# A change to a kernel

A Trainium2 kernel in raw Bass. Each change is traced through the code before it is run; then its result is given, and at the end why.

## The inputs

From the reference program:

~~~python
D_MODEL = 1024
BATCH = 1
SEQ = 256
DEPTH = 1
GRID_W = 64
CTX_LEN = 256
HEAD_DIM = 64
A_HEADS = 4
R_HEADS = 4
R_DK = 64
R_DV = 128
A_QK = A_HEADS * 2 * HEAD_DIM
A_V = A_HEADS * 2 * HEAD_DIM
R_QK = R_HEADS * R_DK
R_V = R_HEADS * R_DV
D_IN = 2 * A_QK + A_V + 2 * R_QK + 2 * R_V
D_MIX = A_V + R_V
Q_BLOCK = 128
RET_CHUNK = 128
ROPE_BASE = 10000.0
N_EXPERTS = 64
N_GROUPS = 8
TOPK_GROUPS = 4
TOP_K = 8
D_EXPERT = D_MODEL // 4
D_SHARED = D_MODEL // 4
ROUTED_SCALE = 2.5
MOE_BLOCK = 128
NORM_EPS = 1e-6
DEPTH_2 = 2
CHUNK = 64
N_EVEN = (DEPTH_2 + 1) // 2
N_ODD = DEPTH_2 // 2
DEEPNORM_ALPHA = (2.0 * DEPTH_2) ** 0.25
DEEPNORM_BETA = (8.0 * DEPTH_2) ** -0.25
D_FF = 2816
N_SUB = 3
LN_EPS = 1e-5
RMS_EPS = 1e-6
NEG_INF = -1e30
A_HEADS_2 = 8
A_HEAD_DIM = 64
A_WIDTH = A_HEADS_2 * A_HEAD_DIM
IDX_HEADS = 8
IDX_DIM = 64
TOPK_MAX = 256
SPARSE_Q_BLOCK = 32
B_HEADS = 4
B_HEAD_DIM = 128
B_WIDTH = B_HEADS * B_HEAD_DIM
CONV_K = 4
EVEN_IN = sum(EVEN_SIZES)
C_HEADS = 16
def setup_inputs(seed=0):
    out = dict(first_inputs(seed))
    for name, value in second_inputs(seed + 1).items():
        if name != "x":
            out[name + "_2"] = value
    return out
def setup_inputs(seed=0):
    import zlib
    import numpy as np
    out = dict(_drawn_inputs(seed))
    spreads = {}
    factors = {'lambda_k1': 8.0,
     'lambda_q2': 8.0,
     'mod_b_2': 3.779,
     'gdn_a_log_2': 8.0,
     'gdn_dt_bias_2': 2.959,
     'gdn_norm_g_2': 8.0,
     'mla_q_norm_g_2': 8.0,
     'mla_kv_norm_g_2': 8.0}
    for name, (base, spread) in spreads.items():
        noise = np.random.default_rng([zlib.crc32(name.encode()), seed]).standard_normal(out[name].shape)
        drawn = base * np.exp(spread * noise) if base else spread * noise
        out[name] = __import__('jax').numpy.asarray(drawn.astype(out[name].dtype))
    for name, factor in factors.items():
        out[name] = (out[name] * factor).astype(out[name].dtype)
    return out
~~~

## The kernel

This version passes the check below. Parts that the changes do not touch are left out, as marked.

~~~python
import math
from contextlib import ExitStack
import numpy as np
import concourse.bass as bass
from concourse import mybir
P = 128
D = 1024
KT = D // P
T = 256
TT = T // P
HALF = 256
N_EXP = 64
# ... lines 13 to 31 left out
DOWN_KT = (8, 8, 6)
# ... lines 33 to 47 left out
def step_order():
# ... lines 49 to 52 left out
    for k in kinds:
# ... lines 54 to 58 left out
        else:
            steps.append(("quad" if k == "q" else "pair", rank[k]))
            rank[k] += 4 if k == "q" else 2
    return steps
STEPS = step_order()
N_STEPS = len(STEPS)
# ... lines 65 to 68 left out
def cap_of(rank):
    if rank >= min(r for kind, r in STEPS if kind == "quad"):
        return CAP
    return 4 * CAP if ("second", rank - rank % 2) in STEPS else 2 * CAP
def step_blocks(step):
    kind, r = step
    if kind == "quad":
# ... lines 76 to 88 left out
def shape_constants():
# ... lines 90 to 95 left out
    axis, half, f = d // 32, (d % 32) // 16, d % 16
# ... lines 97 to 100 left out
    for q in range(P):
        if half[q] == 0:
# ... lines 103 to 138 left out
    before = np.concatenate([(kt * P + p)[:, None] < tok[None, :] for kt in range(2)], axis=1).astype(np.float32)
# ... lines 140 to 148 left out
    for step in STEPS[2:]:
        if step[0] == "over":
            blocks = [2 * step[1] + g // 2 for g in range(4)]
            want += [-1.0] * 4
            low += blocks
            off += [2 * CAP * i + CAP * (g % 2) for g, i in enumerate(blocks)]
        else:
            want += [r for r, _ in step_blocks(step)]
            low += [-NOWHERE] * 4
            off += [o for _, o in step_blocks(step)]
# ... lines 159 to 162 left out
def build(nc, A, out, h2_rows, moe_rows):
# ... lines 164 to 169 left out
    with ctx:
# ... lines 171 to 203 left out
        PS = ctx.enter_context(nc.psum_tensor("ps", [P, 8, 512], F32))
# ... lines 205 to 227 left out
        uses = {}
        def take(name, bank, full=None, free=None):
# ... lines 230 to 247 left out
        def plan(name, bank, full=None, free=None):
# ... lines 249 to 324 left out
        plan("moe_tab", 7, full=("table_full", N_TABLES), free=("posted", N_TABLES))
# ... lines 326 to 334 left out
        OVER_AT = [i for i in range(N_STEPS) if STEPS[i][0] == "over"]
        LOADED = [i for i in range(N_STEPS) if STEPS[i][0] in ("pair", "quad")]
        RUNS = {i: [j for j in (i, i + 1) if j == i or STEPS[j:j + 1] == [("second", STEPS[i][1])]] for i in LOADED}
        NEED = []
        for i in range(N_STEPS + 1):
            for at, part in ((i, "up"), (i - 1, "down")):
                if at in LOADED:
                    n_exp = 4 if STEPS[at][0] == "quad" else 2
                    NEED += [(at, part, x) for x in (range(n_exp) if part == "up" else range(n_exp // 2))]
        CELL = {part: n for n, part in enumerate(NEED)}
# ... lines 345 to 359 left out
        def up_cells(at):
            return range(4 if STEPS[at][0] == "quad" else 2)
# ... lines 362 to 368 left out
        def plan_units(tag, n, gate, up, down):
# ... lines 370 to 373 left out
            for e in range(n):
# ... lines 375 to 379 left out
                else:
                    for m, name in enumerate(("gate", "up")):
# ... lines 382 to 385 left out
            for p, bank in enumerate((4, 6, 4)):
# ... lines 387 to 426 left out
        hyb_turn = [hyb_slots[:n].count(kind) + 1 for n, kind in enumerate(hyb_slots)]
# ... lines 428 to 432 left out
        for n, kind in enumerate(hyb_slots):
# ... lines 434 to 485 left out
        for n, w in enumerate([256, 256, 160]):
# ... lines 487 to 511 left out
        def wait(eng, pair):
            eng.wait_ge(S(pair[0]), pair[1])
# ... lines 514 to 671 left out
        ROOT = {n: k + 1 for k, n in enumerate(["first", "heads_a", "heads_r", "second", "third", "ln0", "l2_q", "l2_k", "delta", "ln1", "ln2", "ln3", "latent", "ln4", "ln5"])}
        block = ctx.enter_context(nc.Block())
        @block.sync
        def _(sp):
# ... lines 676 to 692 left out
            def base(n, *free):
# ... lines 694 to 700 left out
                if part == "up":
                    half, pair = divmod(x, len(up_cells(at)) // 2)
                    cols = slice(half * SLOT, (half + 1) * SLOT)
# ... lines 704 to 706 left out
                rank = STEPS[at][1] + 2 * pair
# ... lines 708 to 762 left out
        def _(pe):
# ... lines 764 to 773 left out
            def occupy(bank, n):
                for _ in range(n):
                    mm(PS[:, bank, 0:T], IDN, K0[:, 0:T], start=True, stop=True)
# ... lines 777 to 925 left out
            def head_spread(names, sel, row, ready):
                wait(pe, ready)
                for n, name in enumerate(names):
# ... lines 929 to 960 left out
            def project_out(tag, k, norm=None, halves=((0, KT),), between=None, first=None):
                for a, z in halves:
                    if tag == "wout":
                        occupy(3, 4)
# ... lines 965 to 988 left out
            def squares_sum(name, k, spare):
                b = open_bank(name)
                for kt in range(KT):
                    if kt == KT - 2:
                        occupy(spare, 3)
# ... lines 994 to 998 left out
            occupy(3, 5)
# ... lines 1000 to 1003 left out
            for kt in range(KT):
                for n, (a, _) in enumerate(GROUPS):
                    if kt == a:
                        occupy(3, (4, 2, 2, 3)[n])
# ... lines 1008 to 1012 left out
            for n in range(4):
                b = open_bank(f"h2t{n}")
                tt, half = n // 2, n % 2
                for q in range(4):
                    last = nc.tensor.transpose(b[:, q * P:(q + 1) * P], U_IN[:, 4 * half + q, tt * P:(tt + 1) * P], IDN)
                full(last, f"h2t{n}")
            def shared_up(g, name):
                b = open_bank(name)
                for m in range(2):
                    for kt in range(KT):
                        last = mm(b[:, m * T:(m + 1) * T], SH_UP[:, kt, g, m * P:(m + 1) * P], U_IN[:, kt, :],
                                  start=kt == 0, stop=kt == KT - 1)
                full(last, name)
            pe.wait_ge(S("shared_up_in"), 16)
            shared_up(0, "sh_gate")
            pe.wait_ge(S("routed"), MASKED)
            b = open_bank("rank")
            for kt in range(TT):
                mm(b[:, 128:192], ONES, ROUTE_X[:, kt, :], start=kt == 0, stop=kt == 1)
            mm(b[:, 0:64], BEFORE[:, 0, 0:P], ROUTE_X[:, 0, :], start=True, stop=True)
            mm(b[:, 64:128], BEFORE[:, 0, P:2 * P], ROUTE_X[:, 0, :], start=True, stop=False)
            full(mm(b[:, 64:128], BEFORE[:, 1, P:2 * P], ROUTE_X[:, 1, :], start=False, stop=True), "rank")
            def by_expert(b, q, src):
                for tt in range(TT):
                    last = nc.tensor.transpose(b[0:N_EXP, q * T + tt * P:q * T + (tt + 1) * P], src[:, tt, :], IDN)
                return last
            pe.wait_ge(S("routed"), WEIGHED)
            b = open_bank("ov_d")
            by_expert(b, 0, ROUTE_D)
            full(by_expert(b, 1, ROUTE_W), "ov_d")
            shared_up(1, "sh_up")
            pe.wait_ge(S("routed"), RANKED)
            full(by_expert(open_bank("ov_p"), 0, ROUTE_G), "ov_p")
            def table(k):
                pe.wait_ge(S("onehot"), k + 1)
                for a in range(2):
                    i = 2 * k + a
                    dw = DW_F[:, i] if i < 2 else DW_S[:, i - 2]
                    for tt in range(TT):
                        for g in range(4):
                            last = mm(TAB[32 * g:32 * g + 32, i, :], OH[k % 2][:, 8 * a + 4 * tt + g, :], dw[:, tt, g, :],
                                      start=tt == 0, stop=tt == 1)
                last.then_inc(S("table_full"), 1)
            b = open_bank("ov_c")
            table(0)
            pe.wait_ge(S("routed"), SORTED_)
            mm(b[0:1, 192:256], C_OWN, E_PERM, start=True, stop=True)
            full(mm(b[0:N_EXP, 128:129], O_UNDER, E_NOV, start=True, stop=True), "ov_c")
            def shared_down(kt):
                b = open_bank(f"sh_y{kt // 2}") if kt % 2 == 0 else PS[:, uses[f"sh_y{kt // 2}"].bank]
                for m in range(2):
                    last = mm(b[:, (kt % 2) * T:(kt % 2 + 1) * T], SH_DOWN[:, m, kt * P:(kt + 1) * P], HID[:, 0, m, :],
                              start=m == 0, stop=m == 1)
                return last
            pe.wait_ge(S("hidden_ready"), 1)
            pe.wait_ge(S("shared_down_in"), 16)
            for kt in range(4):
                shared_down(kt)
            pe.wait_ge(S("routed"), CHOSEN)
            for name, q in (("sel_p", 2), ("sel_d", 0), ("sel_w", 1)):
                b = open_bank(name)
                if name == "sel_p":
                    mm(b[:, 2 * SORTED:2 * SORTED + N_BLOCKS], C_EROW, E_SELB, start=True, stop=True)
                else:
                    wait(pe, uses["ov_d"].free)
                for tt in range(TT):
                    tok = lambda a: OV_T[:, a, tt * P:(tt + 1) * P]
                    c = tt * SORTED
                    if name == "sel_p":
                        mm(b[:, c:c + SORTED], tok(2), SEL, start=True, stop=False)
                        last = mm(b[:, c:c + SORTED], tok(3), SEL_T, start=False, stop=True)
                    else:
                        mm(b[:, c:c + SORTED], tok(q), SEL, start=True, stop=False)
                        last = mm(b[:, c:c + SORTED], tok(q), SEL_T, start=False, stop=True)
                full(last, name)
            for kt in range(4, KT):
                last = shared_down(kt)
            last.then_inc(S("units_down"), 1)
            for name in ("sel_d", "sel_w"):
                wait(pe, uses[name].free)
            pe.wait_ge(S("posted"), 1)
            table(1)
            def gather_in(i):
                bs = [open_bank(f"mx{i}{x}") for x in "ab"]
                pe.wait_ge(S(f"rows_in{i % LOOKAHEAD}"), 16 * (i // LOOKAHEAD + 1))
                for k in range(KT):
# ... lines 1099 to 1104 stand in the diff
                    wait(pe, uses[f"mx{i}{x}"].free)
                kind = STEPS[i][0]
# ... lines 1107 to 1112 stand in the diff
                        ws = [w[:, half * SLOT:(half + 1) * SLOT] for w in OVER_UP]
                    else:
                        n = len(up_cells(at)) // 2
                        parts = [(at, "up", n * half + x) for x in range(n)]
                        for part in parts:
                            wait(pe, cell_in(CELL[part]))
                        ws = [cell(*part)[:, e, :] for part in parts for e in range(2)]
                    ws = [w.rearrange("p (k n) -> p k n", k=KT // 2) for w in ws]
                    z = P // len(ws)
                    for k in range(KT // 2):
                        for e, w in enumerate(ws):
                            last = mm(b[z * e:z * e + z, :], xt[:, 2 * half + k // 2, k % 2, z * e:z * e + z], w[:, k, :],
                                      start=half == 0 and k == 0, stop=half == 1 and k == KT // 2 - 1)
                    if half == 0:
                        last.then_inc(S("half_read"), 1)
                full(last, f"mg{i}")
            def hidden_turn(i):
                b = open_bank(f"mh{i}")
                wait(pe, uses[f"mg{i}"].free)
                h = HID[:, i % 2, 0, :].rearrange("p (n m) -> p m n", m=2)
                for m in range(2):
                    last = nc.tensor.transpose(b[:, m * P:(m + 1) * P], h[:, m, :], IDN)
                full(last, f"mh{i}")
            def down(i):
                bs = [open_bank(f"my{i}{y}") for y in "ab"]
                wait(pe, uses[f"mh{i}"].free)
                kind = STEPS[i][0]
                if kind == "over":
                    pe.wait_ge(S("over_down"), 32 * (OVER_AT.index(i) + 1))
                    ws = OVER_DOWN
                else:
                    at = i - 1 if kind == "second" else i
                    parts = [(at, "down", x) for x in range(2 if kind == "quad" else 1)]
                    for part in parts:
                        wait(pe, cell_in(CELL[part]))
                    ws = [cell(*part)[:, e, :] for part in parts for e in range(2)]
                w = [x.rearrange("p (m n) -> p m n", m=2) for x in ws]
                z = P // len(w)
                ht = HID[:, i % 2, 1, :].rearrange("p (m n) -> p m n", m=2)
                for y in range(2):
                    for m in range(2):
                        for e in range(len(w)):
                            last = mm(bs[y][z * e:z * e + z, :], ht[:, m, z * e:z * e + z],
                                      w[e][:, m, y * 512:(y + 1) * 512], start=m == 0, stop=m == 1)
                    full(last, f"my{i}{'ab'[y]}")
            gather_in(0)
            for i in range(N_STEPS):
                gate_up(i)
                if i:
                    hidden_turn(i - 1)
                if i + 1 < N_STEPS:
                    gather_in(i + 1)
                if i:
                    down(i - 1)
                for k in (2 + 2 * i, 3 + 2 * i):
                    if k < N_TABLES:
                        if k % 2 == 0:
                            pe.wait_ge(S("posted"), k)
                        table(k)
            hidden_turn(N_STEPS - 1)
            down(N_STEPS - 1)
            pe.wait_ge(S("routed"), SELECTED)
            def add_kept(n, i):
                for y in "ab":
                    wait(pe, uses[f"my{i}{y}"].free)
                for kt in (2 * n, 2 * n + 1):
                    mm(y_of(kt), YB[i % 4][:, kt * P:(kt + 1) * P], KEPT_AT[KEPT.index(i)],
                       start=i == KEPT[0] and kt % 2 == 0, stop=False)
            for n in (3, 0):
                open_bank(f"moe_r{n}")
                for i in KEPT[:-1]:
                    add_kept(n, i)
            for n in (1, 2):
                open_bank(f"moe_r{n}")
                for i in KEPT:
                    add_kept(n, i)
            for n in (3, 0):
                add_kept(n, KEPT[-1])
            wait(pe, back_in(7))
            for k in range(2):
# ... lines 1193 to 1202 left out
            occupy(2, 5)
            pe.wait_ge(S("rinv"), ROOT["third"])
            spread_row("third_row", STAT)
            occupy(2, 4)
            def fast(banks, w, sums, turned, src, k0, half, sums_at, first=True, last=True):
                x, y = (PS[:, b, :] for b in banks)
                at = lambda z, r: z[:, r * P:(r + 1) * P]
                block = lambda i, j: w[:, j * half:(j + 1) * half, i * P:(i + 1) * P]
                tok = lambda j, t: src[:, k0 + j * half:k0 + (j + 1) * half, t * P:(t + 1) * P]
# ... lines 1212 to 1215 left out
                for n, (dst, a, b) in enumerate(terms):
                    if n == 3:
                        pe.wait_ge(S("sums_ready"), sums_at)
                    for kt in range(half):
                        ins = mm(dst, a[:, kt, :], b[:, kt, :], start=first and n < 2 and kt == 0,
                                 stop=last and n > 4 and kt == half - 1)
                return ins
            def units(tag, phase, norm):
# ... lines 1224 to 1238 left out
                def up(e):
                    for m, name in enumerate(("gate", "up")):
# ... lines 1241 to 1247 left out
                def down(p, c):
# ... lines 1249 to 1257 left out
                    if p < 3:
# ... lines 1259 to 1261 left out
                        half = DOWN_KT[c] // 2
                        ins = fast((a, a + 1), w, down_sums(i)[:, :, 0:half], down_t(c)[:, :, 0:half], HIDA, k0, half,
# ... lines 1264 to 1279 left out
            def layer_norm(tag, k, ytag):
                b = open_bank(f"{tag}_sum")
                c = open_bank(f"{tag}_sq")
                for n, bank in enumerate((b, c)):
# ... lines 1284 to 1296 left out
                if tag != "ln5":
                    wait(pe, uses[f"{tag}_shift"].free)
                    occupy(0, 2)
                pe.wait_ge(S("recip"), ROOT[tag])
                spread_row(f"{tag}_rinv", STAT)
                if tag != "ln5":
                    occupy(0, 4)
            def u_ready(phase, kt):
                for n, (a, _) in enumerate(GROUPS):
# ... lines 1306 to 1331 left out
            def pair_up(names, L0, phase):
# ... lines 1333 to 1337 left out
                for kt in range(KT):
                    u_ready(phase, kt)
                    for n, b in enumerate(banks):
# ... lines 1341 to 1413 left out
            def delta_beside(h):
                if h in (0, 1):
                    hyb_product(BZ_AT + 1, (h,))
                if h == 2:
                    for n, name in enumerate(("l2_q", "l2_k")):
# ... lines 1419 to 1472 left out
            for n in range(2):
                if n == 0:
                    occupy(2, 4)
# ... lines 1476 to 1480 left out
            occupy(2, 9)
# ... lines 1482 to 1584 left out
            occupy(6, 8)
# ... lines 1586 to 1595 left out
            occupy(6, 5)
# ... lines 1597 to 1602 left out
            occupy(6, 9)
# ... lines 1604 to 1651 left out
        def _(act):
# ... lines 1653 to 1761 left out
            for n in range(4):
                tt, half = n // 2, n % 2
                b = full(f"h2t{n}")
                for kt in range(4):
                    dst = H2T[:, tt, :].rearrange("p (l k h) -> p k h l", l=8, k=8)[:, 4 * half + kt]
# ... lines 1767 to 1774 left out
            for c, name in enumerate(("sel_d", "sel_w")):
# ... lines 1776 to 1856 left out
            for n, kind in enumerate(hyb_slots[:BZ_AT]):
# ... lines 1858 to 1916 left out
            def delta_beside(h):
# ... lines 1918 to 1928 left out
                if h == 2:
                    for n, name in enumerate(("l2_q", "l2_k")):
# ... lines 1931 to 1993 left out
            for n, (a, z) in enumerate(LAST_GROUPS):
# ... lines 1995 to 2094 left out
        def _(dve):
# ... lines 2096 to 2185 left out
            def mod_item(key, row, *outs):
# ... lines 2187 to 2189 left out
                for h, dst in enumerate(outs):
# ... lines 2191 to 2335 left out
            for n, (a, z) in enumerate(GROUPS):
# ... lines 2337 to 2383 left out
            for tt in range(TT):
                for c, src in enumerate((ROUTE_D, ROUTE_W)):
# ... lines 2386 to 2478 left out
            def select_kept():
                for g in range(T // CAP):
                    ins = ts_(TOKENS[:, CAP * g:CAP * g + CAP], C_SLOT, CAP * g - 1.0, AD)
                for j, i in enumerate(KEPT):
# ... lines 2483 to 2525 left out
            def weight_sums(w, dst):
                half = w.shape[-2] // 2
                block = lambda i, j: w[..., j * half:(j + 1) * half, i * P:(i + 1) * P]
# ... lines 2529 to 2561 left out
            def turn(tag, c, src, dst):
                half = src.shape[1] // 2
                tok = lambda j, t: src[:, j * half:(j + 1) * half, t * P:(t + 1) * P]
                d = lambda n: dst[:, n, 0:half, :]
# ... lines 2566 to 2649 left out
            def new_input(k, src, rinv, mean=None):
                bias = mean is not None
                row = full(rinv)[:, 0:T]
                for n, (a, z) in enumerate(GROUPS):
# ... lines 2654 to 2670 left out
            def layer_norm(k, tag, ytag):
# ... lines 2672 to 2702 left out
                for n, src in enumerate((AXS, SQ)):
# ... lines 2704 to 2726 left out
                else:
# ... lines 2728 to 2730 left out
                    for n, (a, z) in enumerate(LAST_GROUPS):
# ... lines 2732 to 2823 left out
            def delta_beside(h):
                if h == 2:
                    dve.wait_ge(S("dec_exp"), 1)
                    link(tt_(DEC, DEC, over(KCH[:, 7, :], 8), M))
                    for n, name in enumerate(("l2_q", "l2_k")):
# ... lines 2829 to 2949 left out
            for n, name in enumerate(("gs_a", "gs_b")):
# ... lines 2951 to 3020 left out
def layouts(inputs):
# ... lines 3022 to 3060 left out
    for n, (c0, width) in enumerate([(0, 256), (256, 256), (512, 160)]):
# ... lines 3062 to 3085 left out
~~~

## The check

Each version is built for the chip and then run in the instruction-level simulator with its race detector on. The run must end, and the outputs must be finite and agree with the reference within bounds. A version can fail by a data race, a semaphore race, a deadlock, NaN or inf, wrong values, a read of memory that it has not written, or a refusal by the build. The simulator fills memory that was never written with NaN and refuses most reads of bytes that still belong to an earlier tile.

## Change 1, to the kernel above

~~~diff
--- before.py
+++ after.py
@@ -1099,6 +1099,7 @@
                     last = nc.tensor.transpose(bs[k // 4][:, (k % 4) * P:(k % 4 + 1) * P], XG[i % LOOKAHEAD][:, k * P:(k + 1) * P], IDN)
                     if k % 4 == 3:
                         full(last, f"mx{i}{'ab'[k // 4]}")
+            QUAD_FILL = dict(zip([i for i, step in enumerate(STEPS) if step[0] == "quad"], (18, 16, 6, 12)))
             def gate_up(i):
                 b = open_bank(f"mg{i}")
                 for x in "ab":
@@ -1107,6 +1108,8 @@
                 at = i - 1 if kind == "second" else i
                 xt = XGT[i % 2]
                 for half in range(2):
+                    if half == 1 and i in QUAD_FILL:
+                        occupy(7, QUAD_FILL[i])
                     if kind == "over":
                         if half == 0:
                             pe.wait_ge(S("over_up"), 32 * (OVER_AT.index(i) + 1))
~~~

### Trace

1. Hunk one adds `QUAD_FILL`, a Python dict built with `gather_in` and `gate_up`: it maps the indices of "quad" steps to 18, 16, 6, 12. Hunk two, inside `for half in range(2)`, calls `occupy(7, QUAD_FILL[i])` when `half == 1` and `i` is a key. `occupy` writes `PS[:, 7, 0:T]`, that is bank 7, 256 fp32 columns (1024 bytes), all partitions, reading `IDN` and `K0[:, 0:T]`. No semaphore, shape or slot changes.

2. The dict first. `zip` ends at the shorter input, so at most four quads get a fill and `i in QUAD_FILL` guards the lookup. `STEPS` is module level and exists here. With four quads the totals are 18+16+6+12 = 52 extra matmuls. `at` and `kind` are set before the loop and are not altered. This closes.

3. Is each new matmul legal? Output is 256 fp32 columns in one bank, under the 512 limit; operands are the ones `occupy(3, 5)` and `occupy(2, 5)` use. Each has `start=True, stop=True`, so nothing depends on old contents. `K0` must hold written bytes during the expert steps; occupy calls stand before (`occupy(3, ...)` in the h2 group loop) and after (`occupy(2, 5)` following `moe_r`). The allocation of `K0` is left out, so a shared buffer in between cannot be excluded; no printed line writes it.

4. Does the filler break the `mg{i}` accumulation? For a quad, half 0 runs k = 0..3 over four column strips of z = 32, with `start` at k = 0. Then 18 fillers run. Then half 1 runs k = 0..3 with `start=False`, and `stop` at k = 3. The Trainium skill's PSUM page states that a first matmul clears written bits only in its own 2 KiB bank on the quadrants written. Bank 7 clears only bank 7, so the sum survives unless `mg{i}` sits in bank 7. The plan of `mg` is left out; the printed plan that names bank 7 is `plan("moe_tab", 7, ...)`.

5. Does the filler overwrite table data still to be read? `moe_tab` is full at `table_full` N_TABLES and free at `posted` N_TABLES, so bank 7 is the home of `TAB`. `table(0)` and `table(1)` come before the loop; trip i issues k = 2+2i and 3+2i. After trip 0 tables 0..3 exist, after trip 6 tables 0..15. Each holds two steps, so for about 30 steps N_TABLES is about 15 and the last is issued near trip 6. A filler in a trip up to about 7 could strike unread tables; the question is where quads stand.

6. Quad position: `rank >= min(r for quad)` gets only `CAP`, so quads hold the highest ranks, the least loaded experts, while pairs and second steps hold the lower ranks. If just four quads covered 16 experts, the other 48 would make 24 pair steps. That favours quads late, past the last table. `step_order` is left out, so interleaving is not excluded.

7. Would a late filler be ordered after the reader of `TAB`? The fill issues no `posted` wait. However `gather_in(i)` waits `rows_in`, and rows for step i are fetched through indices from table i // 2, at trip 26 table 13. Also `wait(pe, uses[f"mg{i}"].free)` and the `mh` waits follow the evacuating engines, whose queues are strict FIFO for ScalarE and VectorE. By a late quad, the posting of every table has been passed, if the posting stands ahead on such a queue; those lines are left out.

8. Later users of bank 7 on PE: matmuls start and complete in program order by the TensorE page, so a later open overwrites the filler with its own `start`. A `moe_r` bank begins with `start=i == KEPT[0] and kt % 2 == 0`, after all fillers.

9. Can a deadlock arise? The fillers wait on nothing, and they are placed after the half 0 increment of `half_read`, so the release of the half 0 slots is not delayed. No cycle is added.

10. Weighing: the riskiest access is the write to bank 7 against the reader of the last tables. What closes it is the table schedule, two tables per trip and so done early, with the `rows_in` waits between. The hidden step order and bank plan leave a possible data race as the main alternative. A pass is forecast.

Verdict before the run: it passes the check (chance of passing: 73 in 100).

### Result

The version failed with a data race.

~~~text
PsumBankConflict: PSUM bank conflict (core 0): PE WRITE(ps) and the earlier DVE READ(ps) both use PSUM bank 7, partitions 0-31, and nothing orders them: the earlier instruction is DVE instruction #482 and engine PE is only synchronized with DVE instructions through #478.
Prior Instruction I-15825 : DVE TensorScalarPtr wait:S[vector_chain]>=167 out=[dt.int32@moe_index_set+80:[[84, 128], [2, 2]]] in=[dt.float32@ps_set+3664:[[4096, 128], [2, 2]], -0.75, dt.float32@small_set+92:[[256, 128], [1, 2]]] op0=AluOpType.add reverse0=False op1=AluOpType.add reverse1=False apply_transpose=False is_tensor_scalar_addr=False is_scalar_tensor_tensor=True is_tensor_tensor_scan=False negate_second_output=False  update:S[vector_chain]++1
Current Instruction I-5225 :  PE Matmult out=[dt.float32@ps_set+3584:[[4096, 128], [1, 256]]] in=[dt.float32@always_set:[[896, 128], [1, 256]], dt.float32@always_set:[[896, 128], [1, 128]]] start_tensor_calc=True stop_tensor_calc=True tile_size=(128, 128) tile_position=(0, 0) 
Prior Instruction Traceback:
  File
~~~

## Trying a fix

The message, cut after its traceback heading, sets the filler's PE write, `ps_set+3584` with 256 columns, against DVE's earlier read at `ps_set+3664`. Since 7 * 512 = 3584, the read starts at column 80 of bank 7, likely `TAB` entries being turned into `moe_index_set`. PE is ordered behind DVE only through #478; the read is #482. Trip i - 1 issues tables 2i and 2i + 1, while the wait for `posted` at 2 + 2i stands after `gate_up(i)`. The added `occupy(7, QUAD_FILL[i])` runs inside `gate_up(i)`, with no such wait before it. A repair needs a bank whose readers PE has already awaited. `gate_up(i)` waits for both `mx{i}` banks. A `posted` wait in mid-step might deadlock if DVE's left-out order puts that posting after `mg{i}`.

~~~diff
--- before.py
+++ after.py
@@ -1110,5 +1110,5 @@
                 for half in range(2):
                     if half == 1 and i in QUAD_FILL:
-                        occupy(7, QUAD_FILL[i])
+                        occupy(uses[f"mx{i}a"].bank, QUAD_FILL[i])
                     if kind == "over":
                         if half == 0:
~~~

The fill leaves bank 7 and goes to the bank of `mx{i}a`, whose free wait precedes it in `gate_up(i)`; the next transposes into it follow in PE order. No semaphore count, wait or space total changes, so no deadlock is added. The risk is the left-out bank plan: `my{i-2}` or `mg{i}`, opened after `mx{i}`, could share that bank and bring a conflict or a lost sum. Separate banks are likely for such overlapping uses. Chance of passing: 84 in 100.

The patched version passed the check.

The run bears out the move to the `mx{i}a` bank. It was not run on a chip. The patch cures the fault: `gate_up(i)` has already waited for that bank's `free` pair, and every fill matmul stays, with no wait added. It gives up only the choice of bank 7. That neither `mg{i}` nor `my{i-2}` shares the bank was a guess at the left-out plan. The try says that a repair needs a bank whose readers PE has awaited. That is too narrow: a wait on PE before the fill that covers the reads of bank 7 would also order it, if it could not deadlock.

## Why change 1 failed

The filler writes columns 0 to 255 of the bank that holds the tables, and no wait on PE before it covers DVE read #482. The plan's `free=("posted", N_TABLES)` names the count that covers every read of the tables. Earlier, no printed PE line but `table` is shown to write it while `moe_tab` was live.

A chip can be harmed (not run): by the Trainium skill's PSUM page, such an overlap raises `PSUM_COLLISION` and corrupts the read. A filler landing first would replace the table values.

The trace in hindsight. Step 7 asked the right question, but its answer was for a late quad only: "By a late quad, the posting of every table has been passed". Its own arithmetic told against the `rows_in` part of this. `rows_in` for step i concerns table i // 2, while trip i issues tables 2 + 2i and 3 + 2i, so row waits trail far behind the tables. At trip 26 they concern table 13. The FIFO argument rested on an assumed position of the posting, and the message shows that for this filler it did not help: the read #482 came behind what PE had awaited, and PE was synchronized with DVE only through #478.

The printed `free=("posted", N_TABLES)` and the bare `occupy` body, which takes no such wait, pointed to the gap. Step 10 repeats the error.

Step 5's estimate of about 15 tables was unsupported. If `TAB` starts at column 0 of the bank and an entry is two columns wide, column 80 is entry 40, hence table 20, issued in trip 9. Step 5's limit of about trip 7 for a harmful filler falls with that estimate, and it took the issue of the last table for its reading. Step 6's late quads stay unproven: neither run shows where the quads stand.

To carry over. When filler matmuls are put into a PSUM bank that a plan gives to other data, find a wait on PE, before each filler, that covers the reads of all that has been written there so far; a wait that reaches the plan's `free` value covers every one. Late issue, or a wait for earlier tables, does not order the filler after the last read.
